# SSD chunk decays taken from per-block totals and one shared exponential, in place of per-group row loads

A Trainium2 kernel in Tile, reviewed for correctness before it was run.

## The reference

~~~python
import math
import jax, jax.numpy as jnp
from jax import lax
import numpy as np
D_MODEL = 1024
BATCH = 1
SEQ = 1024
DEPTH = 1
N_META = 16
BLOCK = 128
N_PAD = BLOCK - N_META
SB_HEADS = 8
SB_HEAD_DIM = 64
SB_WIDTH = SB_HEADS * SB_HEAD_DIM
SSM_HEADS = 16
SSM_HEAD_DIM = 64
SSM_WIDTH = SSM_HEADS * SSM_HEAD_DIM
SSM_GROUPS = 2
SSM_STATE = 128
CONV_K = 4
CONV_CH = SSM_WIDTH + 2 * SSM_GROUPS * SSM_STATE
MLA_HEADS = 8
Q_LORA = 384
KV_LORA = 256
QK_NOPE = 64
QK_ROPE = 32
V_HEAD = 64
MLA_WIDTH = MLA_HEADS * V_HEAD
ROPE_BASE = 10000.0
MIX_WIDTH = SB_WIDTH + SSM_WIDTH + MLA_WIDTH
D_FF = -(-8 * D_MODEL // (3 * 256)) * 256
IN_SPLITS = (SB_WIDTH, SB_WIDTH, SB_WIDTH, SSM_WIDTH, CONV_CH, SSM_HEADS, Q_LORA, KV_LORA, QK_ROPE)
IN_DIM = 3 * SB_WIDTH + SSM_WIDTH + CONV_CH + SSM_HEADS + Q_LORA + KV_LORA + QK_ROPE
EPS = 1e-6
kernel_name = "hymba_sb_ssd_mla_hybrid"
F32 = jnp.float32
def rmsnorm(x, g):
    xf = x.astype(F32)
    y = xf * lax.rsqrt(jnp.mean(xf * xf, axis=-1, keepdims=True) + EPS)
    return (y * g.astype(F32)).astype(x.dtype)
def rope_tables(length):
    pos = (jnp.arange(length) - N_PAD).astype(F32)
    inv = ROPE_BASE ** (-jnp.arange(0, QK_ROPE, 2, dtype=F32) / QK_ROPE)
    ang = pos[:, None] * inv[None, :]
    return jnp.cos(ang), jnp.sin(ang)
def apply_rope(x, cos, sin):
    xf = x.astype(F32)
    x1, x2 = jnp.split(xf, 2, axis=-1)
    return jnp.concatenate([x1 * cos - x2 * sin, x1 * sin + x2 * cos], axis=-1).astype(x.dtype)
def sweep_query_blocks(block_fn, q):
    b, L, h, d = q.shape
    nb = L // BLOCK
    qb = jnp.moveaxis(q.reshape(b, nb, BLOCK, h, d), 1, 0)
    starts = jnp.arange(nb) * BLOCK
    out = lax.map(lambda a: block_fn(a[0], a[1]), (qb, starts))
    return jnp.moveaxis(out, 0, 1).reshape(b, L, h, out.shape[-1])
def stick_breaking_attention(q, k, v, valid):
    L = k.shape[1]
    scale = 1.0 / math.sqrt(SB_HEAD_DIM)
    kidx = jnp.arange(L)
    kf = k.astype(F32)
    vf = v.astype(F32)
    def block(qb, start):
        qidx = start + jnp.arange(BLOCK)
        mask = (kidx[None, :] < qidx[:, None]) & valid[None, :]
        z = jnp.einsum('bqhd,bkhd->bhqk', qb.astype(F32), kf) * scale
        log_1m = jnp.where(mask, jax.nn.log_sigmoid(-z), 0.0)
        between = lax.cumsum(log_1m, axis=3, reverse=True) - log_1m
        w = jnp.exp(jnp.where(mask, jax.nn.log_sigmoid(z) + between, -jnp.inf))
        return jnp.einsum('bhqk,bkhd->bqhd', w, vf)
    return sweep_query_blocks(block, q).astype(q.dtype)
def mla_attention(q, k, v, valid):
    L = k.shape[1]
    scale = 1.0 / math.sqrt(QK_NOPE + QK_ROPE)
    kidx = jnp.arange(L)
    kf = k.astype(F32)
    vf = v.astype(F32)
    def block(qb, start):
        qidx = start + jnp.arange(BLOCK)
        mask = (kidx[None, :] <= qidx[:, None]) & valid[None, :]
        s = jnp.einsum('bqhd,bkhd->bhqk', qb.astype(F32), kf) * scale
        p = jax.nn.softmax(jnp.where(mask, s, -1e30), axis=-1)
        return jnp.einsum('bhqk,bkhd->bqhd', p, vf)
    return sweep_query_blocks(block, q).astype(q.dtype)
def ssd_chunked(xh, dt, a, bm, cm):
    b, L, H, P = xh.shape
    G, N = bm.shape[2], bm.shape[3]
    J = H // G
    nc = L // BLOCK
    X = (xh * dt[..., None]).reshape(b, nc, BLOCK, G, J, P)
    dA = (dt * a).reshape(b, nc, BLOCK, G, J)
    Acs = jnp.cumsum(dA, axis=2)
    Bc = bm.reshape(b, nc, BLOCK, G, N)
    Cc = cm.reshape(b, nc, BLOCK, G, N)
    tri = jnp.tril(jnp.ones((BLOCK, BLOCK), dtype=bool))
    seg = Acs[:, :, :, None] - Acs[:, :, None, :]
    Ldec = jnp.exp(jnp.where(tri[None, None, :, :, None, None], seg, -jnp.inf))
    CB = jnp.einsum('bclgn,bcsgn->bclsg', Cc, Bc)
    y_diag = jnp.einsum('bclsgj,bcsgjp->bclgjp', CB[..., None] * Ldec, X)
    decay = jnp.exp(Acs[:, :, -1:] - Acs)
    states = jnp.einsum('bclgn,bclgjp->bcgjpn', Bc, X * decay[..., None])
    chunk_decay = jnp.exp(Acs[:, :, -1])
    def step(carry, inp):
        cd, st = inp
        return carry * cd[..., None, None] + st, carry
    init = jnp.zeros((b, G, J, P, N), F32)
    _, prev = lax.scan(step, init, (jnp.moveaxis(chunk_decay, 1, 0), jnp.moveaxis(states, 1, 0)))
    prev = jnp.moveaxis(prev, 0, 1)
    y_off = jnp.einsum('bclgn,bcgjpn->bclgjp', Cc, prev) * jnp.exp(Acs)[..., None]
    return (y_diag + y_off).reshape(b, L, H, P)
def ssd_mixer(z, xbc, dt_raw, conv_w, conv_b, dt_bias, a_log, d_skip, norm_g, valid):
    b, L, _ = xbc.shape
    xbc = xbc * valid[None, :, None].astype(xbc.dtype)
    xbc = lax.conv_general_dilated(
        xbc, conv_w[:, None, :].astype(xbc.dtype), window_strides=(1,), padding=[(CONV_K - 1, 0)],
        dimension_numbers=('NWC', 'WIO', 'NWC'), feature_group_count=CONV_CH) + conv_b.astype(xbc.dtype)
    xbc = jax.nn.silu(xbc)
    xs, bm, cm = jnp.split(xbc, [SSM_WIDTH, SSM_WIDTH + SSM_GROUPS * SSM_STATE], axis=-1)
    xh = xs.reshape(b, L, SSM_HEADS, SSM_HEAD_DIM).astype(F32)
    bm = bm.reshape(b, L, SSM_GROUPS, SSM_STATE).astype(F32)
    cm = cm.reshape(b, L, SSM_GROUPS, SSM_STATE).astype(F32)
    dt = jax.nn.softplus(dt_raw.astype(F32) + dt_bias.astype(F32)) * valid[None, :, None].astype(F32)
    a = -jnp.exp(a_log.astype(F32))
    y = ssd_chunked(xh, dt, a, bm, cm) + xh * d_skip.astype(F32)[:, None]
    y = y.reshape(b, L, SSM_WIDTH)
    return rmsnorm(y * jax.nn.silu(z.astype(F32)), norm_g).astype(z.dtype)
def setup_inputs(seed: int = 0) -> dict:
    key = jax.random.key(seed)
    ks = jax.random.split(key, 24)
    def dense(k, shape, fan_in):
        return jax.random.normal(k, shape, F32) * fan_in ** -0.5
    def gain(k, shape):
        return 1.0 + 0.02 * jax.random.normal(k, shape, F32)
    dt0 = jnp.exp(jax.random.uniform(ks[6], (DEPTH, SSM_HEADS), F32, math.log(1e-3), math.log(1e-1)))
    return {
        "x": jax.random.normal(ks[0], (BATCH, SEQ, D_MODEL), F32),
        "meta_tokens": jax.random.normal(ks[1], (N_META, D_MODEL), F32),
        "mix_norm_g": gain(ks[2], (DEPTH, D_MODEL)),
        "w_in": dense(ks[3], (DEPTH, D_MODEL, IN_DIM), D_MODEL),
        "conv_w": dense(ks[4], (DEPTH, CONV_K, CONV_CH), CONV_K),
        "conv_b": 0.02 * jax.random.normal(ks[5], (DEPTH, CONV_CH), F32),
        "dt_bias": dt0 + jnp.log(-jnp.expm1(-dt0)),
        "a_log": jnp.log(jax.random.uniform(ks[7], (DEPTH, SSM_HEADS), F32, 1.0, 16.0)),
        "d_skip": gain(ks[8], (DEPTH, SSM_HEADS)),
        "ssm_norm_g": gain(ks[9], (DEPTH, SSM_WIDTH)),
        "q_norm_g": gain(ks[10], (DEPTH, Q_LORA)),
        "w_uq": dense(ks[11], (DEPTH, Q_LORA, MLA_HEADS * (QK_NOPE + QK_ROPE)), Q_LORA),
        "kv_norm_g": gain(ks[12], (DEPTH, KV_LORA)),
        "w_ukv": dense(ks[13], (DEPTH, KV_LORA, MLA_HEADS * (QK_NOPE + V_HEAD)), KV_LORA),
        "w_out": dense(ks[14], (DEPTH, MIX_WIDTH, D_MODEL), MIX_WIDTH),
        "ffn_norm_g": gain(ks[15], (DEPTH, D_MODEL)),
        "w_gate": dense(ks[16], (DEPTH, D_MODEL, D_FF), D_MODEL),
        "w_up": dense(ks[17], (DEPTH, D_MODEL, D_FF), D_MODEL),
        "w_down": dense(ks[18], (DEPTH, D_FF, D_MODEL), D_FF),
        "final_norm_g": gain(ks[19], (D_MODEL,)),
    }
def reference(x, meta_tokens, mix_norm_g, w_in, conv_w, conv_b, dt_bias, a_log, d_skip, ssm_norm_g,
              q_norm_g, w_uq, kv_norm_g, w_ukv, w_out, ffn_norm_g, w_gate, w_up, w_down, final_norm_g):
    b = x.shape[0]
    dt = x.dtype
    h = jnp.concatenate([
        jnp.zeros((b, N_PAD, D_MODEL), dt),
        jnp.broadcast_to(meta_tokens.astype(dt)[None], (b, N_META, D_MODEL)),
        x], axis=1)
    L = h.shape[1]
    valid = jnp.arange(L) >= N_PAD
    cos, sin = rope_tables(L)
    split_at = [int(o) for o in np.cumsum(IN_SPLITS)[:-1]]
    for i in range(DEPTH):
        hn = rmsnorm(h, mix_norm_g[i])
        proj = hn @ w_in[i].astype(dt)
        sb_q, sb_k, sb_v, ssm_z, ssm_xbc, ssm_dt, c_q, c_kv, k_r = jnp.split(proj, split_at, axis=-1)
        o_sb = stick_breaking_attention(
            sb_q.reshape(b, L, SB_HEADS, SB_HEAD_DIM),
            sb_k.reshape(b, L, SB_HEADS, SB_HEAD_DIM),
            sb_v.reshape(b, L, SB_HEADS, SB_HEAD_DIM), valid).reshape(b, L, SB_WIDTH)
        o_ssm = ssd_mixer(ssm_z, ssm_xbc, ssm_dt, conv_w[i], conv_b[i], dt_bias[i], a_log[i],
                          d_skip[i], ssm_norm_g[i], valid)
        q = (rmsnorm(c_q, q_norm_g[i]) @ w_uq[i].astype(dt)).reshape(b, L, MLA_HEADS, QK_NOPE + QK_ROPE)
        q_nope, q_rope = jnp.split(q, [QK_NOPE], axis=-1)
        q_rope = apply_rope(q_rope, cos[None, :, None, :], sin[None, :, None, :])
        kv = (rmsnorm(c_kv, kv_norm_g[i]) @ w_ukv[i].astype(dt)).reshape(b, L, MLA_HEADS, QK_NOPE + V_HEAD)
        k_nope, v_mla = jnp.split(kv, [QK_NOPE], axis=-1)
        k_rope = apply_rope(k_r, cos[None], sin[None])
        q_mla = jnp.concatenate([q_nope, q_rope], axis=-1)
        k_mla = jnp.concatenate(
            [k_nope, jnp.broadcast_to(k_rope[:, :, None, :], (b, L, MLA_HEADS, QK_ROPE))], axis=-1)
        o_mla = mla_attention(q_mla, k_mla, v_mla, valid).reshape(b, L, MLA_WIDTH)
        h = h + jnp.concatenate([o_sb, o_ssm, o_mla], axis=-1) @ w_out[i].astype(dt)
        fn = rmsnorm(h, ffn_norm_g[i])
        h = h + (jax.nn.silu(fn @ w_gate[i].astype(dt)) * (fn @ w_up[i].astype(dt))) @ w_down[i].astype(dt)
    return rmsnorm(h, final_norm_g)[:, BLOCK:, :]
_drawn_inputs = setup_inputs
def setup_inputs(seed=0):
    import zlib
    import numpy as np
    out = dict(_drawn_inputs(seed))
    spreads = {}
    factors = {'mix_norm_g': 2.806,
     'conv_b': 3.101,
     'd_skip': 64.0,
     'ssm_norm_g': 15.896,
     'q_norm_g': 8.0,
     'kv_norm_g': 8.0,
     'ffn_norm_g': 4.675,
     'final_norm_g': 8.068}
    for name, (base, spread) in spreads.items():
        noise = np.random.default_rng([zlib.crc32(name.encode()), seed]).standard_normal(out[name].shape)
        drawn = base * np.exp(spread * noise) if base else spread * noise
        out[name] = __import__('jax').numpy.asarray(drawn.astype(out[name].dtype))
    for name, factor in factors.items():
        out[name] = (out[name] * factor).astype(out[name].dtype)
    return out
~~~

## The kernel before

This version passed the check below.

Parts that the change does not touch are left out, as marked.

~~~python
import math
from contextlib import ExitStack
import numpy as np
import concourse.bass as bass
import concourse.tile as tile
from concourse import mybir
from concourse.masks import make_identity
from concourse._compat import with_exitstack
F32 = mybir.dt.float32
F32R = mybir.dt.float32r
BF16 = mybir.dt.bfloat16
AF = mybir.ActivationFunctionType
ALU = mybir.AluOpType
AX = mybir.AxisListType
PSUM = bass.MemoryType.PSUM
DRAM = bass.MemoryType.DRAM
D = 1024
KT = D // 128
SEQ = 1024
META = 16
T = SEQ + META
NQ = SEQ // 128
SB_HEADS = 8
MLA_HEADS = 8
SSM_HEADS = 16
CONV_CH = 1536
NCONV = CONV_CH // 128
Q_LORA = 384
KV_LORA = 256
D_FF = 2816
NF = D_FF // 128
NPLAIN = 2
EPS = 1e-6
NEG = -1e30
CH_ALL = [(0, 272), (272, 384), (656, 384)]
CH_REAL = [(0, 512), (512, 512)]
CH_SHORT = [(0, 384), (384, 384), (768, 256)]
BLOCKS = [(0, META)] + [(META + 128 * b, 128) for b in range(NQ)]
# ... lines 39 to 50 left out
def tile_hybrid_block(ctx: ExitStack, tc: tile.TileContext, a: dict):
    nc = tc.nc
    act, dve, pool, pe, sp = nc.scalar, nc.vector, nc.gpsimd, nc.tensor, nc.sync
    PE, DVE, ACT, SP = (getattr(mybir.EngineType, e) for e in ("PE", "DVE", "Activation", "SP"))
# ... lines 55 to 58 left out
    dram = ctx.enter_context(tc.tile_pool(name="dram", bufs=1, space=DRAM))
    const = ctx.enter_context(tc.tile_pool(name="const", bufs=1))
    wa = ctx.enter_context(tc.tile_pool(name="wa", bufs=2))
    s_vsb = dram.tile([T + 1, 512], F32, name="s_vsb")
    s_osbh = dram.tile([4, 128, SEQ], F32, name="s_osbh")
    s_osbl = dram.tile([4, 128, SEQ], F32, name="s_osbl")
    s_omla = dram.tile([4, 128, SEQ], F32, name="s_omla")
    s_ossm = dram.tile([8, 128, SEQ], F32, name="s_ossm")
    s_h = dram.tile([8, 128, SEQ], F32, name="s_h")
    s_hops = dram.tile([NF // 2, 8, 128, 512], F32, name="s_hops")
    s_w2 = dram.tile([NF // 2, 128, 512], F32, name="s_w2")
    s_hid = dram.tile([2 * NPLAIN, 128, SEQ], F32, name="s_hid")
    s_y = dram.tile([8, 128, SEQ], F32, name="s_y")
    s_xs = dram.tile([NCONV, 128, T], F32, name="s_xs")
    s_ckv = dram.tile([2, 128, T], F32, name="s_ckv")
    s_cq = dram.tile([3, 128, SEQ], F32, name="s_cq")
    s_kr = dram.tile([64, T], F32, name="s_kr")
    s_krot = dram.tile([32, T], F32, name="s_krot")
    s_kn = dram.tile([4, 128, T], F32, name="s_kn")
    s_qn = dram.tile([4, 128, SEQ], F32, name="s_qn")
    s_qr = dram.tile([2, 128, SEQ], F32, name="s_qr")
    s_v = dram.tile([9, 128, 512], F32, name="s_v")
    s_sum = dram.tile([9, 16, 128], F32, name="s_sum")
    s_inv = dram.tile([MLA_HEADS, SEQ], F32, name="s_inv")
    scratch = wa.tile([128, 1024], F32, tag="wraw", bufs=1, name="masks")
    make_identity(nc, scratch[:, 0:128])
    identr = const.tile([128, 128], F32R, name="identr")
    act.copy(identr, scratch[:, 0:128])
    ident = f32(identr)
    ones = const.tile([128, 128], F32, name="ones")
    dve.memset(ones, 1.0)
    halfcol = const.tile([128, 1], F32, name="halfcol")
    dve.memset(halfcol, 0.5)
    mhalf = const.tile([128, 9], F32, name="mhalf")
    dve.memset(mhalf, -0.5)
    sb_mask = const.tile([128, T], F32, name="sb_mask")
    mla_mask = const.tile([128, 512], F32, name="mla_mask")
# ... lines 96 to 102 left out
    gmix = const.tile([128, KT], F32, name="gmix")
    sp.dma_start(gmix, a["gmix"])
    def load_w(src, cols=1024, wp=None, make=None):
        wp = wp or wa
        raw = wp.tile([128, 1024], F32, tag="wraw", bufs=1, name="wraw")
        sp.dma_start(raw[:, :cols], src)
        hi = make("whi") if make else wp.tile([128, 1024], F32R, tag="whi", name="whi")
        act.copy(hi[:, :cols], raw[:, :cols])
        lo = make("wlo") if make else wp.tile([128, 1024], F32R, tag="wlo", name="wlo")
        pool.tensor_tensor(lo[:, :cols], raw[:, :cols], f32(hi[:, :cols]), op=ALU.subtract)
        return hi, lo
    def dense_fm(dpool, w, nkt, m, mov, chunks, evac):
        hi, lo = w
        for c0, n in chunks:
            ps = dpool.tile([128, 512], F32, tag="d", name="d_ps")
# ... lines 118 to 126 left out
    def token_rstd(cols, ps, squares, blocks, width, bufs=1):
# ... lines 128 to 133 left out
        r = cols.tile([128, nb], F32, tag=f"rc{nb}", bufs=bufs, name="rc")
# ... lines 135 to 148 left out
    dpool = ctx.enter_context(tc.tile_pool(name="dpsum", bufs=2, space=PSUM))
    tp_st = ExitStack()
    tp = tp_st.enter_context(tc.tile_pool(name="tp", bufs=2, space=PSUM))
    def bank():
        return dpool.tile([128, 512], F32, tag="d", name="d_ps")
    hn_stack = ExitStack()
    ctx_sb = ExitStack()
    keep = hn_stack.enter_context(tc.tile_pool(name="keep", bufs=1))
    AT = keep.tile([128, 9, 16], F32, name="AT")
    DT = keep.tile([128, 9, 16], F32, name="DT")
    tri = keep.tile([128, 128], F32, name="tri")
    fl = hn_stack.enter_context(tc.tile_pool(name="fl", bufs=2))
    def fill_tile(tag, name):
        return fl.tile([128, 388 if tag == "craw" else 384], F32, tag=tag, name=name)
    hnp = hn_stack.enter_context(tc.tile_pool(name="hnp", bufs=1))
    HH = [hnp.tile([128, T], F32R, name=f"hnh{k}") for k in range(KT)]
    HL = [hnp.tile([128, T], F32R, name=f"hnl{k}") for k in range(KT)]
    p0_st = ExitStack()
    p0 = p0_st.enter_context(tc.tile_pool(name="p0", bufs=1))
    ps0 = p0_st.enter_context(tc.tile_pool(name="ps0", bufs=1, space=PSUM))
    sbq = ctx_sb.enter_context(tc.tile_pool(name="sbq", bufs=4, side="right", reuse_waits="tile"))
    sbv = ctx_sb.enter_context(tc.tile_pool(name="sbv", bufs=2, side="right", reuse_waits="tile"))
    xT = p0.tile([128, KT, T], F32, name="xT")
    raws = [sbq.tile([128, 1024], F32, tag=tag, name="raw") for tag in ("KS", "KS", "K", "K")]
    sqs = [sbq.tile([128, 1024], F32, tag="Q", name="sqs") for _ in range(2)]
    def value_tile(name):
        return sbv.tile([128, 2304], F32R, tag="V", name=name)
# ... lines 176 to 179 left out
    def first_weight(raw, src, hi, lo, engines, first_hi=None):
        m = 1024 // len(engines)
        for j, eng in enumerate(engines):
# ... lines 183 to 186 left out
            else:
                act.copy(hi[:, c], raw[:, c])
            eng.tensor_tensor(lo[:, c], raw[:, c], f32(hi[:, c]), op=ALU.subtract)
        return hi, lo
    def first_operands(i):
        c = slice(CH_ALL[i][0], sum(CH_ALL[i]))
        for k in range(KT):
            g = gmix[:, k : k + 1]
            act.activation(HH[k][:, c], xT[:, k, c], AF.Identity, scale=g)
            dve.scalar_tensor_tensor(HL[k][:, c], xT[:, k, c], g, f32(HH[k][:, c]), ALU.mult, ALU.subtract)
    def chunk_squares(i):
        c0, n = CH_ALL[i]
# ... lines 199 to 210 left out
    def chunk_rstd(i, acc):
        n = CH_ALL[i][1]
        blocks = [(t0 - CH_ALL[i][0], w) for t0, w in BLOCKS[3 * i : 3 * i + 3]]
        ssum = ps0.tile([128, 4], F32, tag="ssum", name="ssum")
        with tc.high_priority(offset=200):
            r = token_rstd(p0, ssum, [acc], blocks, D, bufs=3)
            rrow = ps0.tile([128, 512], F32, tag="rrow", bufs=1, name="rrow")
            spread(rrow, r, blocks, 0)
            row = p0.tile([128, 384], F32, tag="row", bufs=3, name="row")
            act.copy(row[:, :n], rrow[:, :n])
        return r, row
    def normalise(i, row):
        c0, n = CH_ALL[i]
        c = slice(c0, c0 + n)
        for k in range(KT):
            hn = xT[:, k, c]
            dve.scalar_tensor_tensor(hn, hn, gmix[:, k : k + 1], row[:, :n], ALU.mult, ALU.mult)
            act.copy(HH[k][:, c], hn)
            (pool if k % 2 else dve).tensor_tensor(HL[k][:, c], hn, f32(HH[k][:, c]), op=ALU.subtract)
    pool.memset(tri, 1.0)
    pool.affine_select(
# ... lines 232 to 235 left out
    def hn_real(kt, c0, n):
        return HH[kt][:, META + c0 : META + c0 + n], HL[kt][:, META + c0 : META + c0 + n]
    def meta_tiles(work):
        tiles = [work.tile([128, 256], F32R, tag=f"pm{e}", bufs=1, name="pm") for e in range(2)]
# ... lines 240 to 242 left out
    def weighted_values(tp, pvp, work, j, rows, V, hh, dram_out, pm, base=None):
        pe_even, pe_odd = rows
        out = pvp.tile([128, 512], F32, tag="pv", name="pv")
        def accumulate(blk, ph, pl, c, n, last):
            if last:
                pe.matmul(out[:64, :n], V[:, blk, hh, 0:64], pl[:, c : c + n], start=False, stop=False)
                pe.matmul(out[:, :n], V[:, blk, hh, :], ph[:, c : c + n], start=False, stop=True)
            else:
                pe.matmul(out[:, :n], V[:, blk, hh, :], ph[:, c : c + n], start=False, stop=False)
                pe.matmul(out[:64, :n], V[:, blk, hh, 0:64], pl[:, c : c + n], start=False, stop=False)
        def split(pt, n):
            nb = 4 if work is not sbb else 2
            ph = work.tile([128, 512], F32R, tag="ph", bufs=nb, name="ph")
            pl = work.tile([128, 512], F32R, tag="pl", bufs=nb, name="pl")
            act.copy(ph[:, :n], pt[:, :n])
            dve.tensor_tensor(pl[:, :n], pt[:, :n], f32(ph[:, :n]), op=ALU.subtract)
            return ph, pl
        pt = tp.tile([128, 512], F32, tag="tp", name="ptm")
        pe.transpose(pt[:META, 0:128], pe_odd[:, 0:META], ident)
        pe.transpose(pt[:META, 128:256], pe_even[:, 0:META], ident)
        act.copy(pm[:META], pt[:META, :256])
        dve.tensor_tensor(pm[32 : 32 + META], pt[:META, :256], f32(pm[:META]), op=ALU.subtract)
        pe.matmul(out[:, :256], V[:, 0, hh, :], pm, start=True, stop=False)
        for g in range(j + 1):
            last = g == j
            pt = tp.tile([128, 512], F32, tag="tp", name="ptg")
            for e in range(2):
                k0 = META + 128 * (2 * g + e)
                pe.transpose(pt[:, e * 256 : e * 256 + 128], pe_odd[:, k0 : k0 + 128], ident)
                if not (last and e == 1):
# ... lines 273 to 277 left out
        half = work.tile([64, 256], F32, tag="half", bufs=1, name="half")
# ... lines 279 to 285 left out
        oT = work.tile([64, 256], F32, tag="oT", bufs=2, name="oT")
# ... lines 287 to 295 left out
        else:
            hi, lo = (work.tile([64, 256], F32R, tag=f"oT{x}", bufs=2, name="oTs") for x in "hl")
            act.copy(hi, oT)
            pool.tensor_tensor(lo, oT, f32(hi), op=ALU.subtract)
            act.dma_start(dram_out[0][:, c], f32(hi))
            sp.dma_start(dram_out[1][:, c], f32(lo))
    def split_values(V, raw, rows, dst, bs):
        act.copy(V[rows, dst, :, 0:64], raw[rows, bs])
        if rows.start > 0:
            return
        pool.tensor_tensor(V[rows, dst, :, 64:128], raw[rows, bs], f32(V[rows, dst, :, 0:64]), op=ALU.subtract)
    def value_parts():
        return (
            (0, [(slice(0, META), slice(0, 1)), (slice(32, 32 + META), slice(0, 1)), (slice(0, 128), slice(1, 5))]),
            (5, [(slice(0, 128), slice(0, 4))]),
        )
    def values_tile(work):
        V = work.tile([128, 2304], F32R, tag="V", name="V")
        pool.memset(f32(V[:, 0:256]), 0.0)
        return V.rearrange("p (b h d) -> p b h d", b=9, h=2)
    def load_values(work, src, p, stage):
        cols = slice(128 * p, 128 * (p + 1))
        V = values_tile(work)
        for b0, parts in value_parts():
            raw = stage.tile([128, 5, 2, 64], F32, tag="vst", bufs=1, name="vst")
# ... lines 321 to 327 left out
    def load_value_steps(work, stage, p):
        cols = slice(128 * p, 128 * (p + 1))
        V = values_tile(work)
        last = work.tile([128, 2, NQ], F32, tag="vlast", name="vlast")
        for half in (slice(0, 64), slice(64, 128)):
            for h in range(2):
                c0 = 128 * p + 64 * h
                src = s_vsb[META + 128 :: 128, c0 : c0 + 64].rearrange("b d -> d b")
                sp.dma_start(last[half, h], src)
        for b0, parts in value_parts():
            raw = stage.tile([128, 5, 2, 64], F32, tag="vst", bufs=1, name="vst")
            prev = stage.tile([128, 5, 2, 64], F32, tag="vsp", bufs=1, name="vsp")
# ... lines 340 to 345 left out
            for rows, bs in parts:
                pool.tensor_tensor(raw[rows, bs], prev[rows, bs], raw[rows, bs], op=ALU.subtract)
                split_values(V, raw, rows, slice(b0 + bs.start, b0 + bs.stop), bs)
        return V, last
    dx = keep.tile([128, 9 * 16], F32, name="dx")
    def step_sizes():
        NC = 9 * 16
        pt = tp.tile([128, 512], F32, tag="tp", name="dtt")
# ... lines 354 to 363 left out
        dve.memset(dx[:, 0:16], 0.0)
        dve.tensor_copy(dx[:META, 0:16], pt[:META, 0:16])
        dve.tensor_copy(dx[:, 16:NC], pt[:, 16:NC])
    def decay_steps():
        NC = 9 * 16
        d1 = fill_tile("craw", "d1")[:, :NC]
        d2 = fill_tile("csig", "d2")[:, :NC]
        dtv = DT.rearrange("p b h -> p (b h)")
        act.activation(d1, dx, AF.Abs)
        act.activation(d1, d1, AF.Exp, scale=-1.0)
        act.activation(acol, acol, AF.Exp)
        dve.tensor_scalar(d2, d1, 2.0, None, ALU.add)
        dve.reciprocal(d2, d2)
        dve.tensor_tensor(d1, d1, d2, op=ALU.mult)
        dve.tensor_tensor(d2, d1, d1, op=ALU.mult)
        dve.tensor_scalar(dtv, d2, 1.0 / 17, None, ALU.mult)
        for k in (15, 13, 11, 9, 7, 5, 3):
            dve.scalar_tensor_tensor(dtv, dtv, 1.0 / k, d2, ALU.add, ALU.mult)
        dve.scalar_tensor_tensor(dtv, dtv, 1.0, d1, ALU.add, ALU.mult)
        dve.tensor_scalar(dtv, dtv, 2.0, None, ALU.mult)
        dve.scalar_tensor_tensor(dtv, dx, 0.0, dtv, ALU.max, ALU.add)
        dve.tensor_scalar(acol, acol, -1.0, None, ALU.mult)
        d13 = d1.rearrange("p (b h) -> p b h", h=16)
        dve.tensor_tensor(d13, DT, acol.unsqueeze(1).to_broadcast([128, 9, 16]), op=ALU.mult)
        return d1
    def running_sums(d1):
        NC = 9 * 16
        pt = tp.tile([128, 512], F32, tag="tp", name="acum")
        pe.matmul(pt[:, :NC], tri, d1, start=True, stop=True)
        dve.tensor_copy(AT.rearrange("p b h -> p (b h)"), pt[:, :NC])
        for i, (t0, n) in enumerate(CH_ALL):
            acs = fill_tile("craw" if i == 2 else "cacc", "acs")[:16]
            pt = tp.tile([128, 512], F32, tag="tp", name="acst")
            for b in range(3 * i, 3 * i + 3):
                b0, w = BLOCKS[b]
                pe.transpose(pt[:16, b0 - t0 : b0 - t0 + w], AT[:w, b, :], ident[:w, :w])
            act.copy(acs[:, :n], pt[:16, :n])
            if i == 0:
                sp.dma_start(s_sum[0, :, :META], acs[:, :META])
            nb = min(3, n // 128)
            src = acs[:, n - 128 * nb : n].rearrange("h (b t) -> h b t", b=nb)
            sp.dma_start(s_sum[3 * i + 3 - nb : 3 * i + 3].rearrange("b h t -> h b t"), src)
    def conv_unit(u):
        lead = 4
# ... lines 408 to 435 left out
    def column_rstd(blocks, nt):
        return token_rstd(keep, bank(), [grow], blocks, 128 * nt)
    def latent_units(w, dst, mov, chunks, blocks):
        nt = w.shape[0]
# ... lines 440 to 468 left out
    def sb_values(g, w, blocks, r=None, banks=None):
        for e, b in enumerate(blocks):
# ... lines 471 to 473 left out
            elif e % 2:
                ps = tp.tile([128, 512], F32, tag="tp", name="v_ps")
            else:
                ps = banks.tile([128, 512], F32, tag="v", bufs=2, name="v_ps")
# ... lines 478 to 484 left out
            with tc.high_priority(offset=1000):
                vs = fl.tile([128, 256], F32, tag="vs", name="vs")
# ... lines 487 to 491 left out
    def sb_project(p):
        Q = [sbq.tile([128, SEQ], F32R, tag="Q", name="Q") for _ in range(2)]
        K = [sbq.tile([128, T], F32R, tag="K", name="K") for _ in range(2)]
        KS = [sbq.tile([128, T], F32R, tag="KS", name="KS") for _ in range(2)]
# ... lines 496 to 502 left out
        def k_evac(ps, c0, n, row=None):
            c = slice(c0, c0 + n)
            ps = over_rms(ps, n, row)
            for h, (mine, other) in enumerate(((lo_h, hi_h), (hi_h, lo_h))):
                act.copy(K[h][mine, c], ps[mine, :n])
                act.copy(KS[h][other, c], ps[mine, :n])
                dve.tensor_tensor(K[h][other, c], ps[mine, :n], f32(K[h][mine, c]), op=ALU.subtract)
                dve.tensor_tensor(KS[h][mine, c], ps[mine, :n], f32(K[h][mine, c]), op=ALU.subtract)
        def q_evac(ps, c0, n, row=None):
            c = slice(c0, c0 + n)
            ps = over_rms(ps, n, row)
            for h, (mine, other) in enumerate(((lo_h, hi_h), (hi_h, lo_h))):
                act.copy(Q[h][mine, c], ps[mine, :n])
                dve.tensor_tensor(Q[h][other, c], ps[mine, :n], f32(Q[h][mine, c]), op=ALU.subtract)
        return (Q, K, KS), k_evac, q_evac
    proj, k_evac, q_evac = sb_project(0)
    def first_pair(name):
        return [wa.tile([128, 1024], F32R, tag=tag, name=name) for tag in ("whi", "wlo")]
# ... lines 521 to 532 left out
    zrow = fl.tile([128, 256], F32, tag="vs", name="zrow")[0:1]
# ... lines 534 to 536 left out
    cw = fl.tile([128, NCONV, 4], F32, bufs=1, name="cw")
    cb = fl.tile([128, NCONV], F32, bufs=1, name="cb")
    dtb = fl.tile([16, 1], F32, bufs=1, name="dtb")
    acol = fl.tile([128, 16], F32, bufs=1, name="acol")
    sp.dma_start(cw, a["conv_w"])
    sp.dma_start(cb, a["conv_b"])
    sp.dma_start(dtb, a["dt_bias"])
    sp.dma_start(acol, a["a_log"].partition_broadcast(128))
    for i, (q0, qn) in enumerate(((0, 256), (256, 384), (640, 384))):
        c0, n = CH_ALL[i]
        if i < 2:
            t1 = META + q0 - c0
            held = []
            dense_fm(dpool, w_k, KT, 128, hn_mov, [(c0, n)], lambda *at: held.append(at))
# ... lines 551 to 574 left out
    with ctx_sb as st:
        sbb = st.enter_context(tc.tile_pool(name="sbb", bufs=2, side="right", reuse_waits="tile"))
        sc = st.enter_context(tc.tile_pool(name="sc1", bufs=3, space=PSUM, reuse_waits="tile"))
        pvp = st.enter_context(tc.tile_pool(name="pv1", bufs=1, space=PSUM, reuse_waits="tile"))
        def sb_row(Qh, Kh, KSh, i):
            n_all = META + 128 * (i + 1)
            cm = sbb.tile([128, T], F32, tag="cm", bufs=4, name="cm")
            qs = Qh[:, 128 * i : 128 * (i + 1)]
            chunks = key_chunks(i)
            for c0, n in chunks[::-1]:
                ps = sc.tile([128, 512], F32, tag="sc", name="sc_ps")
                pe.matmul(ps[:, :n], qs, Kh[:, c0 : c0 + n], start=True, stop=False)
                pe.matmul(ps[:, :n], qs, KSh[:, c0 : c0 + n], start=False, stop=True)
                act.activation(cm[:, c0 : c0 + n], ps[:, :n], AF.Sigmoid, scale=-0.125)
            rev = cm[:, 0:n_all][:, ::-1]
# ... lines 590 to 592 left out
        def sb_attend(p, proj, values):
            Q, K, KS = proj
            for h in range(2):
                for j in range(NQ // 2):
                    rows = [sb_row(Q[h], K[h], KS[h], 2 * j + e) for e in range(2)]
                    weighted_values(tp, pvp, sbb, j, rows, values[0], h, [x[p, 64 * h : 64 * (h + 1)] for x in (s_osbh, s_osbl)], pms[j % 2], values[1])
                    if p == 1 and h == 0 and j == 1:
                        with tc.issue_after(last_on(PE)), tc.issue_after(last_on(DVE)), tc.issue_after(last_on(ACT)):
# ... lines 601 to 624 left out
    ga = ctx.enter_context(tc.tile_pool(name="ga", bufs=1, side="right", reuse_waits="tile"))
    grow = ga.tile([128, T], F32, name="grow")
    with ExitStack() as st:
        la = st.enter_context(tc.tile_pool(name="la", bufs=1, side="right", reuse_waits="tile"))
        p2_st = ExitStack()
        p2 = p2_st.enter_context(tc.tile_pool(name="p2", bufs=2, side="right", reuse_waits="tile"))
        yps = st.enter_context(tc.tile_pool(name="yps", bufs=4, space=PSUM, reuse_waits="tile"))
        dsk = p2.tile([128, 8], F32, bufs=1, name="dsk")
        sp.dma_start(dsk, a["d_skip"])
        S = [p2.tile([128, 512], F32, bufs=1, name=f"S{g}") for g in range(2)]
        def ssd_chunk(c):
            n = META if c == 0 else 128
            t0 = 0 if c == 0 else META + 128 * (c - 1)
            xs = p2.tile([128, 8, 128], F32, tag="xs", name="xs")
            bc = p2.tile([128, 4, 128], F32, tag="bc", name="bc")
            sp.dma_start(bc[:, :, :n], s_xs[8:12, :, t0 : t0 + n].rearrange("j p t -> p j t"))
            sp.dma_start(xs[:, :, :n], s_xs[0:8, :, t0 : t0 + n].rearrange("j p t -> p j t"))
            if c > 0:
                y = p2.tile([128, 8, 128], F32, tag="y", name="y")
                pool.tensor_tensor(y, xs, dsk.unsqueeze(2).to_broadcast([128, 8, 128]), op=ALU.mult)
            X = p2.tile([128, D], F32, tag="X", name="X")
            Xd = p2.tile([128, D], F32, tag="Xd", bufs=1, name="Xd")
            for g in range(2):
                gs = slice(512 * g, 512 * (g + 1))
                hs = slice(8 * g, 8 * g + 8)
                pt = tp.tile([128, 512], F32, tag="tp", name="xtp")
                for e in range(4):
                    pe.transpose(pt[:n, e * 128 : (e + 1) * 128], xs[:, 4 * g + e, :n], ident)
                dve.tensor_tensor(
                    heads(X[:n, gs]), heads(pt[:n]), DT[:n, c, hs].unsqueeze(2).to_broadcast([n, 8, 64]), op=ALU.mult
                )
            if c < 8:
                btok = p2.tile([128, 256], F32, tag="btok", bufs=1, name="btok")
                pt = tp.tile([128, 512], F32, tag="tp", name="btp")
# ... lines 659 to 661 left out
            for g in range(2):
                gs = slice(512 * g, 512 * (g + 1))
                hs = slice(8 * g, 8 * g + 8)
                cd = p2.tile([128, 8], F32, tag="cd", name="cd")
                dec = p2.tile([128, 8], F32, tag="dec", name="dec")
                L = p2.tile([128, 8, 128], F32, tag="L", name="L")
                ea = p2.tile([128, 4, 128], F32, tag="yt", bufs=1, name="ea")
                R = p2.tile([128, 8, 128], F32, tag="R", bufs=4, name="R")
                sp.dma_start(R[:, :, :n], s_sum[c, hs, :n].partition_broadcast(128))
                if c < 8:
                    act.activation(cd, R[:, :, n - 1], AF.Exp)
                    dve.tensor_tensor(dec[:n], R[:n, :, n - 1], AT[:n, c, hs], op=ALU.subtract)
                if c > 0:
                    for e in range(2):
                        half = slice(64 * e, 64 * e + 64)
                        act.activation(ea[half], R[half, e::2, :], AF.Exp)
                    for h in range(8):
                        act.activation(
                            L[:, h, :], R[:, h, :], AF.Relu, scale=-1.0, bias=AT[:, c, 8 * g + h : 8 * g + h + 1]
                        )
                if c < 8:
                    act.activation(dec[:n], dec[:n], AF.Exp)
                    pool.tensor_tensor(
                        heads(Xd[:n, gs]), heads(X[:n, gs]), dec[:n].unsqueeze(2).to_broadcast([n, 8, 64]), op=ALU.mult
                    )
                if c > 0:
                    act.activation(L, L, AF.Exp, scale=-1.0)
                    pcb = tp.tile([128, 512], F32, tag="tp", name="cbp")
                    pe.matmul(pcb[:, :128], bc[:, g, :], bc[:, 2 + g, :], start=True, stop=True)
                    cbm = p2.tile([128, 128], F32, tag="cbm", name="cbm")
                    dve.tensor_tensor(cbm, pcb[:, :128], tri, op=ALU.mult)
                    dve.tensor_tensor(L, L, cbm.unsqueeze(1).to_broadcast([128, 8, 128]), op=ALU.mult)
                    yo = yps.tile([128, 512], F32, tag="y", name="yo")
                    for j in range(4):
                        ts = slice(128 * j, 128 * (j + 1))
                        pe.matmul(yo[:, ts], S[g][:, ts], bc[:, 2 + g, :], start=True, stop=True)
                    dve.tensor_tensor(ea, ea, yo.rearrange("p (j t) -> p j t", j=4), op=ALU.mult)
                if c < 8:
                    sps = yps.tile([128, 512], F32, tag="y", name="sps")
                    pe.matmul(sps, btok[:n, g * 128 : (g + 1) * 128], Xd[:n, gs], start=True, stop=True)
                    if c == 0:
                        dve.tensor_copy(S[g], sps)
                    else:
                        pool.tensor_tensor(
                            heads(S[g]), heads(S[g]), cd.unsqueeze(2).to_broadcast([128, 8, 64]), op=ALU.mult
                        )
                        dve.tensor_tensor(S[g], S[g], sps, op=ALU.add)
                if c > 0:
                    yd = yps.tile([128, 512], F32, tag="y", name="yd")
                    for h in range(8):
                        hh = 8 * g + h
                        pe.matmul(
                            yd[64 * (h % 2) : 64 * (h % 2) + 64, 128 * (h // 2) : 128 * (h // 2 + 1)],
                            X[:, hh * 64 : (hh + 1) * 64], L[:, h, :], start=True, stop=True,
                        )
                    yg = y[:, 4 * g : 4 * g + 4]
# ... lines 718 to 726 left out
        gq = la.tile([128, 3], F32, name="gq")
        gkv = la.tile([128, 2], F32, name="gkv")
        sp.dma_start(gq, a["q_g"])
        sp.dma_start(gkv, a["kv_g"])
        def row_tile(name):
            return la.tile([128, T], F32, tag="lraw", bufs=4, name=name)
        def latent(src, nt, n, gain, r, blocks, chunks, scale=1.0):
            H, L = [], []
            for u in range(nt):
                raw = row_tile("lraw")
                sp.dma_start(raw[:, :n], src[u])
                hi = la.tile([128, T], F32R, tag="lat", bufs=6, name="lhi")
                lo = la.tile([128, T], F32R, tag="lat", bufs=6, name="llo")
                act.activation(hi[:, :n], raw[:, :n], AF.Copy, scale=gain[:, u : u + 1])
                dve.scalar_tensor_tensor(
                    lo[:, :n], raw[:, :n], gain[:, u : u + 1], f32(hi[:, :n]), ALU.mult, ALU.subtract
                )
                H.append(hi)
                L.append(lo)
            row = la.tile([128, T], F32, tag="lrow", bufs=1, name="lrow")
# ... lines 747 to 790 left out
        for c0, n in CH_SHORT:
# ... lines 792 to 794 left out
            dense_fm(dpool, w2, 3, 128, cq_mov, [(c0, n)], lambda ps, *_: banks.append(ps))
            for half, (op, ta, tb) in enumerate(((ALU.subtract, ct, sn), (ALU.add, sn, ct))):
                t = fill_tile("cacc", "rope")
                dve.tensor_tensor(rot[half][:, c], banks[0][:, :n], ta[:, c], op=ALU.mult)
# ... lines 799 to 802 left out
    def h_tile(name, dt=F32):
        return hp.tile([128, SEQ], dt, tag="h", name=name)
    def hid_tile(name, dt=F32R):
        return hid.tile([128, SEQ], dt, tag="hid", name=name)
    def h_tile(name, dt=F32):
        return hp.tile([128, SEQ], dt, tag="h", name=name)
    with ExitStack() as st:
        ml = st.enter_context(tc.tile_pool(name="ml", bufs=2, side="right", reuse_waits="tile"))
        mr = st.enter_context(tc.tile_pool(name="mr", bufs=2, side="right", reuse_waits="tile"))
        sc = st.enter_context(tc.tile_pool(name="sc4", bufs=3, space=PSUM, reuse_waits="tile"))
        pvp = st.enter_context(tc.tile_pool(name="pv4", bufs=1, space=PSUM, reuse_waits="tile"))
        def mla_load(h):
# ... lines 815 to 819 left out
            ):
                raw = ml.tile([128, T], F32, tag="st", name="st")
                for src, r0, r1 in parts:
                    sp.dma_start(raw[r0:r1, :cols], src)
                hi = ml.tile([128, T], F32R, tag=f"hi{cols}", name="mhi")
                lo = ml.tile([128, T], F32R, tag=f"lo{cols}", name="mlo")
                for c in (slice(0, 512), slice(512, cols)):
                    act.copy(hi[:96, c], raw[:96, c])
                    pool.tensor_tensor(lo[:96, c], raw[:96, c], f32(hi[:96, c]), op=ALU.subtract)
                out += [hi, lo]
            return out
        def mla_row(proj, i, total):
            QH, QL, KH, KL = proj
            n_all = META + 128 * (i + 1)
            pr = mr.tile([128, T], F32, tag="pr", bufs=4, name="pr")
            qh = QH[:96, 128 * i : 128 * (i + 1)]
# ... lines 836 to 838 left out
            sm = mr.tile([128, 8], F32, tag="sm", bufs=6, name="sm")
            banks = []
            for x, (c0, n) in enumerate(chunks):
                ps = sc.tile([128, 512], F32, tag="sc", name="sc_ps")
                last = x == nch - 1
                pe.matmul(ps[:, :n], qh, KH[:96, c0 : c0 + n], start=True, stop=False)
                pe.matmul(ps[:, :n], ql, KH[:96, c0 : c0 + n], start=False, stop=False)
                pe.matmul(ps[:, :n], qh, KL[:96, c0 : c0 + n], start=False, stop=True)
# ... lines 847 to 865 left out
        def mla_head(c):
            nonlocal V
            p, h = c // 2, c % 2
            if h == 0:
                V = load_values(mr, s_v, p, ml)
            proj = mla_load(c)
            inv = mr.tile([128, NQ], F32, tag="inv", bufs=2, name="inv")
# ... lines 873 to 878 left out
        def inverse_sums(c, inv, i0, i1):
            n = i1 - i0
            pt = tp.tile([128, 512], F32, tag="tp", name="invt")
            pe.transpose(pt[:n, 0:128], inv[:, i0:i1], ident)
            rows = mr.tile([NQ, 128], F32, tag="invr", bufs=1, name="invr")[:n]
            dve.reciprocal(rows, pt[:n, 0:128])
            sp.dma_start(s_inv[c, 128 * i0 : 128 * i1].rearrange("(i p) -> i p", p=128), rows)
        V = None
# ... lines 887 to 893 left out
        hp = h_st.enter_context(tc.tile_pool(name="hp", bufs=8, reuse_waits="tile"))
        gssm = ga.tile([128, KT], F32, name="gssm")
# ... lines 896 to 898 left out
        xr = xr_st.enter_context(tc.tile_pool(name="xr", bufs=10, reuse_waits="tile"))
        def xr_tile(dt=F32R):
            return xr.tile([128, 1024], dt, tag="raw", name="raw")
        def xr_raw():
            return xr.tile([128, 1024], F32, tag="tmp", bufs=2, name="xraw")
        def out_rows(src, k0, nk, weights):
            H, L = [], []
# ... lines 906 to 935 left out
    pp = ctx.enter_context(tc.tile_pool(name="pp", bufs=6, space=PSUM, reuse_waits="tile"))
    HALF = (slice(0, 512), slice(512, 1024))
    def ffn_bank():
        return pp.tile([128, 512], F32, tag="b", name="b_ps")
# ... lines 940 to 946 left out
    UH, UL = {}, {}
    cols = ctx.enter_context(tc.tile_pool(name="cols", bufs=1, side="right", reuse_waits="tile"))
    gffn = cols.tile([128, KT], F32, name="gffn")
    sp.dma_start(gffn, a["ffn_g"])
    gfin = cols.tile([128, KT], F32, name="gfin")
    sp.dma_start(gfin, a["fin_g"])
    hid = ctx.enter_context(tc.tile_pool(name="hid", bufs=9, side="right", reuse_waits="tile"))
    hic = ctx.enter_context(tc.tile_pool(name="hic", bufs=1, side="right", reuse_waits="tile"))
    hib = ctx.enter_context(tc.tile_pool(name="hib", bufs=2, side="right", reuse_waits="tile"))
    tq = ctx.enter_context(tc.tile_pool(name="tq", bufs=10, side="right", reuse_waits="tile"))
    ub_st = ExitStack()
    ub = ub_st.enter_context(tc.tile_pool(name="ub", bufs=5, side="right", reuse_waits="tile"))
    ue = ub_st.enter_context(tc.tile_pool(name="ue", bufs=2, side="right", reuse_waits="tile"))
    uc = ub_st.enter_context(tc.tile_pool(name="uc", bufs=1, side="right", reuse_waits="tile"))
    def q_tile(name):
        return tq.tile([128, 512], F32, tag="q", name=name)
# ... lines 963 to 975 left out
    def hid_tile(name, dt=F32R):
# ... lines 977 to 979 left out
        return pl.tile([128, SEQ], dt, tag="hid", bufs=bufs, name=name)
    def raw_tile(pl, src=None, dt=F32):
        t = pl.tile([128, 1024], dt, tag="raw", bufs={"ub": 5, "ue": 2, "uc": 1}.get(pl.name, 8), name="raw")
# ... lines 983 to 1017 left out
    f1a = f1_st.enter_context(tc.tile_pool(name="f1a", bufs=1, reuse_waits="tile"))
    f1x = f1_st.enter_context(tc.tile_pool(name="f1x", bufs=6, reuse_waits="tile"))
    def f1_tile(pl, tag, bufs, cols=512, dt=F32):
        return pl.tile([128, cols], dt, tag=tag, bufs=bufs, name=tag)
# ... lines 1022 to 1024 left out
    class GateUp:
# ... lines 1026 to 1029 left out
        def load_early(self):
            for src in (a["w_gate"], a["w_up"]):
                raw = wa.tile([128, 1024], F32, tag="wraw", bufs=1, name="wraw")
# ... lines 1033 to 1038 left out
        def load(self, first=True):
            for j, src in enumerate((a["w_gate"], a["w_up"])):
# ... lines 1041 to 1048 left out
                hi = wa.tile([128, 1024], F32R, tag="whi", name="whi")
                lo = wa.tile([128, 1024], F32R, tag="wlo", name="wlo")
                split(hi, lo, raw[0], pool)
                self.w.append({1: (hi[:, HALF[0]], lo[:, HALF[0]]), 2: (hi[:, HALF[1]], lo[:, HALF[1]])})
        def sums(self):
            if self.p == 0:
                self.s2 = [q_tile("s2") for _ in range(2)]
            else:
                both = wa.tile([128, 1024], F32, tag="wraw", bufs=1, name="s2")
# ... lines 1058 to 1111 left out
        def top_first(self):
            A = self.A = [ffn_bank() for _ in range(2)]
# ... lines 1114 to 1122 left out
        def rest(self):
            B = [ffn_bank() for _ in range(2)]
# ... lines 1125 to 1131 left out
            C = [ffn_bank() for _ in range(2)]
# ... lines 1133 to 1148 left out
    NP = NF // 2
# ... lines 1150 to 1257 left out
    for p in range(1, NP):
# ... lines 1259 to 1264 left out
        if p == NP - 1:
            ub_st.close()
            fr = ctx.enter_context(tc.tile_pool(name="fr", bufs=1, side="right", reuse_waits="tile"))
# ... lines 1268 to 1270 left out
    fo = ctx.enter_context(tc.tile_pool(name="fo", bufs=1, reuse_waits="tile"))
    f2 = ctx.enter_context(tc.tile_pool(name="f2", bufs=1, reuse_waits="tile"))
# ... lines 1273 to 1278 left out
    def operand():
        nonlocal nop
        t = fo.tile([128, 1024], F32R, tag="op", bufs=4, name="op") if nop % 16 >= 12 else hid_tile("op")
        nop += 1
        return t
    hT = [f2.tile([128, SEQ], F32, name=f"hF{k}") for k in range(KT)]
    both = wa.tile([128, 1024], F32, tag="wraw", bufs=1, name="E1")
    E1 = [t[:, s] for t in (grow, both) for s in HALF]
    pending = []
    def operands(i, p):
# ... lines 1289 to 1308 left out
        if i == 1 and p < NPLAIN + 2:
            hi, lo = (wa.tile([128, 1024], F32R, tag=f"w{x}", name=f"w{x}") for x in ("hi", "lo"))
# ... lines 1311 to 1327 left out
    A = banks4()
# ... lines 1329 to 1331 left out
    B = banks4()
# ... lines 1333 to 1344 left out
    C = banks4()
# ... lines 1346 to 1373 left out
    def last_part(t0, n, by_pe=False, between=None):
# ... lines 1375 to 1399 left out
        with tc.high_priority(offset=1000):
            if sums:
                r = ga.tile([128, len(blocks)], F32, tag="rl", name="rl")
# ... lines 1403 to 1413 left out
    def last_norm(t0, n, row, by_pool, ng):
# ... lines 1415 to 1417 left out
        for o in range(KT):
            if o % ng == 0:
                t = f2.tile([128, 1024], F32, tag="raw", bufs=8, name="outt")[:, : ng * n].rearrange("p (o t) -> p o t", o=ng)
# ... lines 1421 to 1427 left out
    rstds = wa.tile([128, 1024], F32, tag="wraw", bufs=1, name="rstds")
# ... lines 1429 to 1439 left out
def _layout(x, meta_tokens, mix_norm_g, w_in, conv_w, conv_b, dt_bias, a_log, d_skip, ssm_norm_g,
# ... lines 1441 to 1459 left out
    return {
# ... lines 1461 to 1488 left out
        "q_cos": np.tile(cos[:, META:], (8, 1)),
        "q_sin": np.tile(sin[:, META:], (8, 1)),
    }
def kernel(**inputs):
# ... lines 1493 to 1498 left out
    aps = {
        k: nc.dram_tensor(f"in_{k}_dram", v.shape, mybir.dt.from_np(v.dtype), kind="ExternalInput").ap()
        for k, v in arrays.items()
    }
    aps["out"] = nc.dram_tensor("out_0_dram", (KT, 128, SEQ), F32, kind="ExternalOutput").ap()
# ... lines 1504 to 1509 left out
~~~

## The change

The chunk totals of the log decay are now formed on the PE by an all-ones matmul beside the running-sum matmul, so every partition holds each block's total. The totals, and the totals minus the running sums, go into `SUMS`. One `Exp` at the start of the SSD phase then yields every `cd` and `dec`. This removes two small activations and a subtraction per group, drops the broadcast row load for the meta block, and lets `R` use three buffers instead of four.

~~~diff
--- before.py
+++ after.py
@@ -347,8 +347,9 @@
                 pool.tensor_tensor(raw[rows, bs], prev[rows, bs], raw[rows, bs], op=ALU.subtract)
                 split_values(V, raw, rows, slice(b0 + bs.start, b0 + bs.stop), bs)
         return V, last
     dx = keep.tile([128, 9 * 16], F32, name="dx")
+    SUMS = keep.tile([128, 2, 9 * 16], F32, name="SUMS")
     def step_sizes():
         NC = 9 * 16
         pt = tp.tile([128, 512], F32, tag="tp", name="dtt")
         def dt_evac(ps, c0, n):
@@ -390,17 +391,20 @@
         NC = 9 * 16
         pt = tp.tile([128, 512], F32, tag="tp", name="acum")
         pe.matmul(pt[:, :NC], tri, d1, start=True, stop=True)
         dve.tensor_copy(AT.rearrange("p b h -> p (b h)"), pt[:, :NC])
+        pt = tp.tile([128, 512], F32, tag="tp", name="asum")
+        pe.matmul(pt[:, :16], ones[:META], d1[:META, :16], start=True, stop=True)
+        pe.matmul(pt[:, 16:NC], ones, d1[:, 16:], start=True, stop=True)
+        dve.tensor_copy(SUMS[:, 0], pt[:, :NC])
+        dve.tensor_tensor(SUMS[:, 1], SUMS[:, 0], AT.rearrange("p b h -> p (b h)"), op=ALU.subtract)
         for i, (t0, n) in enumerate(CH_ALL):
             acs = fill_tile("craw" if i == 2 else "cacc", "acs")[:16]
             pt = tp.tile([128, 512], F32, tag="tp", name="acst")
             for b in range(3 * i, 3 * i + 3):
                 b0, w = BLOCKS[b]
                 pe.transpose(pt[:16, b0 - t0 : b0 - t0 + w], AT[:w, b, :], ident[:w, :w])
             act.copy(acs[:, :n], pt[:16, :n])
-            if i == 0:
-                sp.dma_start(s_sum[0, :, :META], acs[:, :META])
             nb = min(3, n // 128)
             src = acs[:, n - 128 * nb : n].rearrange("h (b t) -> h b t", b=nb)
             sp.dma_start(s_sum[3 * i + 3 - nb : 3 * i + 3].rearrange("b h t -> h b t"), src)
     def conv_unit(u):
@@ -628,8 +632,10 @@
         la = st.enter_context(tc.tile_pool(name="la", bufs=1, side="right", reuse_waits="tile"))
         p2_st = ExitStack()
         p2 = p2_st.enter_context(tc.tile_pool(name="p2", bufs=2, side="right", reuse_waits="tile"))
         yps = st.enter_context(tc.tile_pool(name="yps", bufs=4, space=PSUM, reuse_waits="tile"))
+        decay = p2.tile([128, 2, 9, 16], F32, bufs=1, name="decay")
+        act.activation(decay.rearrange("p e b h -> p e (b h)"), SUMS, AF.Exp)
         dsk = p2.tile([128, 8], F32, bufs=1, name="dsk")
         sp.dma_start(dsk, a["d_skip"])
         S = [p2.tile([128, 512], F32, bufs=1, name=f"S{g}") for g in range(2)]
         def ssd_chunk(c):
@@ -661,27 +667,22 @@
                 act.copy(btok[:n], pt[:n, :256])
             for g in range(2):
                 gs = slice(512 * g, 512 * (g + 1))
                 hs = slice(8 * g, 8 * g + 8)
-                cd = p2.tile([128, 8], F32, tag="cd", name="cd")
-                dec = p2.tile([128, 8], F32, tag="dec", name="dec")
+                cd, dec = decay[:, 0, c, hs], decay[:, 1, c, hs]
                 L = p2.tile([128, 8, 128], F32, tag="L", name="L")
                 ea = p2.tile([128, 4, 128], F32, tag="yt", bufs=1, name="ea")
-                R = p2.tile([128, 8, 128], F32, tag="R", bufs=4, name="R")
-                sp.dma_start(R[:, :, :n], s_sum[c, hs, :n].partition_broadcast(128))
-                if c < 8:
-                    act.activation(cd, R[:, :, n - 1], AF.Exp)
-                    dve.tensor_tensor(dec[:n], R[:n, :, n - 1], AT[:n, c, hs], op=ALU.subtract)
                 if c > 0:
+                    R = p2.tile([128, 8, 128], F32, tag="R", bufs=3, name="R")
+                    sp.dma_start(R, s_sum[c, hs].partition_broadcast(128))
                     for e in range(2):
                         half = slice(64 * e, 64 * e + 64)
                         act.activation(ea[half], R[half, e::2, :], AF.Exp)
                     for h in range(8):
                         act.activation(
                             L[:, h, :], R[:, h, :], AF.Relu, scale=-1.0, bias=AT[:, c, 8 * g + h : 8 * g + h + 1]
                         )
                 if c < 8:
-                    act.activation(dec[:n], dec[:n], AF.Exp)
                     pool.tensor_tensor(
                         heads(Xd[:n, gs]), heads(X[:n, gs]), dec[:n].unsqueeze(2).to_broadcast([n, 8, 64]), op=ALU.mult
                     )
                 if c > 0:
~~~

## The check

The check is the build for the chip, then a run in the instruction-level simulator with its race detector on. The run must end, and the outputs must be finite and agree with the reference within bounds. The ways it can end:

A. it passes
B. a data race: two accesses to the same memory (SBUF, PSUM or DRAM) that nothing orders, a PSUM bank conflict among them
C. a semaphore race: a wait that different increments can meet, or an increment or clear that is not ordered with a wait and can change what the wait sees
D. deadlock or hang: instructions wait on each other for ever, whether the build finds the cycle, the simulator stops, or the run times out
E. NaN or inf turns up in an output or on the way
F. wrong values: finite, but they differ from the reference by more than the check allows
G. a read of memory that was never written or still holds another tile's data, or an access out of bounds
H. the build refuses the kernel: no space, an operand or instruction that the hardware rules do not allow, or a check of the builder such as low-precision accumulation
I. the chip stops the program with an error

## The review, before the run

**Totals matmul.** Block 0 contracts only `ones[:META]` with `d1[:META, :16]`, and blocks 1 to 8 contract all 128 rows. The shapes agree: [16,128] with [16,16], and [128,128] with [128,128]. Both matmuls write one bank with `start=True` on disjoint columns. The Trainium skill's PSUM page says such a start clears written bits, not data, and neither group accumulates further. `yo` already packs four started matmuls into one bank the same way. Safe.

**Layout.** `SUMS[:, 0]`, `SUMS[:, 1]` and the flattened `AT` are all [128,144]. `decay` is [128,2,9,16], so `decay[:, 0, c, hs]` is [128,8] in the same b-major order as `AT`. Every element of `SUMS` and `decay` is written.

**DRAM `s_sum`.** The block 0 write is removed, and its only shown reader now sits under `c > 0`. Rows 1–2, 3–5 and 6–8 are still written by the three trips (nb = 2, 3, 3). Safe.

**`R` with three slots.** There are sixteen tiles, each written by one DMA and read by the `ea` and `L` activations. Those readers depend on no later `R`, so three slots cost overlap only.

**Ordering.** `decay` has one ACT write and later Pool reads, all through tracked tiles. The call of `running_sums` is not shown. It must precede the new activation, and the later use of `AT` in the SSD phase suggests that it does.

**Space.** `SUMS` and `decay` add 1152 bytes per partition each. In the SSD phase the dropped `R` slot returns 4096 bytes. The earlier phase with `HH`, `HL` and `xT` gets no such refund, so a small risk remains there.

**Used values.** For blocks 1 to 8, total minus running sum is at most zero apart from rounding. `cd` and `dec[:n]` equal the old values up to rounding.

**Least trusted place: the range of the exponential.** The line is `act.activation(decay.rearrange("p e b h -> p e (b h)"), SUMS, AF.Exp)`. It covers all 128 partitions of block 0, of which only 16 are tokens. The old code exponentiated `dec[:n]`, which was 16 rows for that block.

The other 112 rows are not neutral:
- `dve.memset(dx[:, 0:16], 0.0)` leaves x = 0 there.
- `decay_steps` computes softplus, so `DT` is ln 2 ≈ 0.693 on those rows.
- `d1` is therefore −0.693·a, with a = exp(a_log) drawn from 1 to 16.
- The `tri` matmul runs over all 128 rows, so `AT[m, 0, h]` for m ≥ 16 also contains −0.693·a·(m − 15).
- The new total stops at row 15. Hence `SUMS[m, 1]` for block 0 is **+0.693·a·(m − 15)**.

At m = 127 this is about 77.6·a. fp32 `Exp` overflows above about 88.7, so any head with a > 1.14 gives inf at that row. For a near 16 the overflow begins near partition 24, and for a = 8 near partition 32. With sixteen heads drawn from 1 to 16, overflow is practically certain.

These entries have no consumer. `dec[:n]` stops at row 16 for c = 0, and block 0's `cd` is unused because `S[g]` is copied there. The final output would stay finite and right, so the outcome turns on whether the simulator rejects a non-finite instruction result. A simulator that poisons unwritten memory with NaN probably does check results on the way. Nothing visible in the old version produced an inf: masks use `NEG = -1e30`, and `L` is clamped by `Relu` before its `Exp`.

Zeroing `SUMS[:, 1]` on the padding rows, or exponentiating block 0 over `[:META]` only, would remove the overflow.

Chances: A 25%, B 2%, C 1%, D 2%, E 61%, F 2%, G 2%, H 4%, I 1%.

Forecast: E.

## The result

The version produced NaN or inf.

~~~text
NonfiniteError: dt.float32@SUMS_165_set:[[288, 128], [1, 288]]_acted has 1360 nonfinite elements, 3.689236111111111%
~~~

## The repair

A later version passed the same check. Against the failing version:

~~~diff
--- before.py
+++ after.py
@@ -390,19 +390,23 @@
     def running_sums(d1):
         NC = 9 * 16
         pt = tp.tile([128, 512], F32, tag="tp", name="acum")
         pe.matmul(pt[:, :NC], tri, d1, start=True, stop=True)
         dve.tensor_copy(AT.rearrange("p b h -> p (b h)"), pt[:, :NC])
         pt = tp.tile([128, 512], F32, tag="tp", name="asum")
         pe.matmul(pt[:, :16], ones[:META], d1[:META, :16], start=True, stop=True)
         pe.matmul(pt[:, 16:NC], ones, d1[:, 16:], start=True, stop=True)
         dve.tensor_copy(SUMS[:, 0], pt[:, :NC])
-        dve.tensor_tensor(SUMS[:, 1], SUMS[:, 0], AT.rearrange("p b h -> p (b h)"), op=ALU.subtract)
+        pool.memset(SUMS[:, 1, :16], 0.0)
+        for rows, c in ((slice(0, META), slice(0, 16)), (slice(0, 128), slice(16, NC))):
+            dve.tensor_tensor(
+                SUMS[rows, 1, c], SUMS[rows, 0, c], AT.rearrange("p b h -> p (b h)")[rows, c], op=ALU.subtract
+            )
         for i, (t0, n) in enumerate(CH_ALL):
             acs = fill_tile("craw" if i == 2 else "cacc", "acs")[:16]
             pt = tp.tile([128, 512], F32, tag="tp", name="acst")
             for b in range(3 * i, 3 * i + 3):
                 b0, w = BLOCKS[b]
                 pe.transpose(pt[:16, b0 - t0 : b0 - t0 + w], AT[:w, b, :], ident[:w, :w])
             act.copy(acs[:, :n], pt[:16, :n])
             nb = min(3, n // 128)
             src = acs[:, n - 128 * nb : n].rearrange("h (b t) -> h b t", b=nb)
~~~

## Why

**Cause.** Two kinds of sum with different lengths meet in block 0. The total stops at the 16 meta tokens: `pe.matmul(pt[:, :16], ones[:META], d1[:META, :16], start=True, stop=True)`. The running sum does not stop there, because `pe.matmul(pt[:, :NC], tri, d1, start=True, stop=True)` contracts all 128 rows. The subtraction into `SUMS[:, 1]` and the later `act.activation(decay.rearrange("p e b h -> p e (b h)"), SUMS, AF.Exp)` both cover all 128 partitions.

**Arithmetic.** The padding rows 16 to 127 of block 0 are not neutral.
- `dve.memset(dx[:, 0:16], 0.0)` leaves x = 0 there. The softplus series in `decay_steps` then gives `DT` = ln 2, and `d1` is −a·ln 2 with a = exp(a_log), between 1 and 16.
- At partition m ≥ 16, `AT` holds the real 16-row sum minus a·ln 2·(m − 15).
- Total minus running sum is therefore +a·ln 2·(m − 15). fp32 `Exp` overflows above about 88.7, that is, when m − 15 exceeds about 128/a.

**The message.** The tool names `SUMS` with 288 columns on 128 partitions, which is 36864 elements, and 1360 of those are 3.689 %. The suffix `_acted` points to the activation that reads `SUMS`. Block 0 has 112 · 16 = 1792 padding entries in `SUMS[:, 1]`, so 1360 is an average of 85 overflowing rows per head. For a uniform on 1 to 16, the mean of 128/a is 128 · ln 16 / 15 ≈ 23.7, so about 88 of the 112 rows are expected to overflow. The count fits.

**Why the earlier version passed.** It applied `Exp` to `dec[:n]` with n = 16 in block 0, so in the code shown the padding rows of the running sum never reached an exponential.

**Repair.** `pool.memset(SUMS[:, 1, :16], 0.0)` gives the padding entries a finite value. The loop's first trip, with rows `slice(0, META)` and columns `slice(0, 16)`, keeps the subtraction off them, so their `Exp` is 1. Both lines are needed: the narrower subtraction alone would leave those rows unwritten for the `Exp` to read. The loop's second trip repeats the old subtraction for blocks 1 to 8, where both sums cover the same 128 rows, and plays no part in the cure.

The repair removes the overflow itself and hides nothing. The shown code never used the infinite entries: `dec[:n]` stops at row 16 for c = 0.

**Not settled.** The drawn `a_log` values are not shown, so 1360 is matched only statistically. The tool does not say whether the elements are inf or NaN; the arithmetic gives +inf. The failing run shows nothing about its own final output.

## On a chip

Probably no harm: the non-finite entries lie in rows 16 to 127 of block 0's `dec`, and the only consumer shown reads `dec[:n]` with n = 16, so the checker is what objects. This rests on the code; no chip run is shown.

## The review in hindsight

The forecast was right, and it named the activation that the tool's message points to. The deciding step was to compare the row range of the new exponential with that of the old one: "The old code exponentiated `dec[:n]`, which was 16 rows for that block." The review then worked out what the other 112 rows hold, through `dx`, `DT`, `d1` and `AT`, instead of taking padding to be zero, and arrived at +0.693·a·(m − 15).

It also saw that no consumer reads those entries, and so let the outcome rest on whether the simulator rejects a non-finite intermediate. That was an inference, and the review marked it as one with 25% on a pass. The first of the two remedies it offered, zeroing the padding rows of `SUMS[:, 1]`, is what the repair does.

## What to carry to other kernels

When several small operations on partial row ranges are merged into one over all partitions, work out what the rows outside the old range hold. Padding that is zero at the input can become nonzero after a softplus and grow through a running sum.

When two sums are subtracted before an exponential, check that both cover the same rows: here one stopped after row 15 and the other did not, and the sign of the difference turned positive. Entries that nothing reads can still fail this check, which rejected a non-finite intermediate result.
